# A change to a kernel

A Trainium2 kernel in raw Bass. Each change is traced through the code before it is run; then its result is given, and at the end why.

## The inputs

From the reference program:

~~~python
D_MODEL = 1024
BATCH = 1
SEQ = 2048
DEPTH = 1
CHUNK = 64
EXPAND = 2
D_MIX = EXPAND * D_MODEL
D_ATTN = D_MIX // 2
D_RET = D_MIX - D_ATTN
ATT_HEAD_DIM = 64
ATT_HEADS = D_ATTN // ATT_HEAD_DIM
ATT_KV_HEADS = 4
ATT_GROUP = ATT_HEADS // ATT_KV_HEADS
WINDOW = 128
WINDOW_CHUNKS = WINDOW // CHUNK
RET_HEADS = 8
RET_V_DIM = D_RET // RET_HEADS
RET_QK_DIM = RET_V_DIM // 2
EPS = 1e-6
SPLIT_SIZES = (
    D_ATTN,
    ATT_KV_HEADS * ATT_HEAD_DIM,
    ATT_KV_HEADS * ATT_HEAD_DIM,
    D_ATTN,
    RET_HEADS * RET_QK_DIM,
    RET_HEADS * RET_QK_DIM,
    D_RET,
    D_RET,
)
D_IN_PROJ = sum(SPLIT_SIZES)
SPLIT_POINTS = tuple(sum(SPLIT_SIZES[:i + 1]) for i in range(len(SPLIT_SIZES) - 1))
kernel_name = "hybrid_swa_retention_block"
_drawn_inputs = setup_inputs
def setup_inputs(seed: int = 0) -> dict:
    key = jax.random.key(seed)
    ks = jax.random.split(key, 8)
    f32 = jnp.float32
    x = jax.random.normal(ks[0], (BATCH, SEQ, D_MODEL), f32)
    norm_gain = 1.0 + 0.02 * jax.random.normal(ks[1], (D_MODEL,), f32)
    w_in = jax.random.normal(ks[2], (D_MODEL, D_IN_PROJ), f32) * D_MODEL ** -0.5
    q_norm_gain = 1.0 + 0.02 * jax.random.normal(ks[3], (ATT_HEAD_DIM,), f32)
    k_norm_gain = 1.0 + 0.02 * jax.random.normal(ks[4], (ATT_HEAD_DIM,), f32)
    sink_logits = 0.5 * jax.random.normal(ks[5], (ATT_HEADS,), f32)
    ret_norm_gain = 1.0 + 0.02 * jax.random.normal(ks[6], (D_RET,), f32)
    w_out = jax.random.normal(ks[7], (D_MIX, D_MODEL), f32) * D_MIX ** -0.5
    return {"x": x, "norm_gain": norm_gain, "w_in": w_in, "q_norm_gain": q_norm_gain,
            "k_norm_gain": k_norm_gain, "sink_logits": sink_logits,
            "ret_norm_gain": ret_norm_gain, "w_out": w_out}
def setup_inputs(seed=0):
    import zlib
    import numpy as np
    out = dict(_drawn_inputs(seed))
    spreads = {}
    factors = {'norm_gain': 3.077,
     'q_norm_gain': 8.0,
     'k_norm_gain': 8.0,
     'sink_logits': 8.0,
     'ret_norm_gain': 7.063}
    for name, (base, spread) in spreads.items():
        noise = np.random.default_rng([zlib.crc32(name.encode()), seed]).standard_normal(out[name].shape)
        drawn = base * np.exp(spread * noise) if base else spread * noise
        out[name] = __import__('jax').numpy.asarray(drawn.astype(out[name].dtype))
    for name, factor in factors.items():
        out[name] = (out[name] * factor).astype(out[name].dtype)
    return out
~~~

## The kernel

This version passes the check below. Parts that the changes do not touch are left out, as marked.

~~~python
from contextlib import ExitStack
import concourse.bass as bass
from concourse import mybir
F32 = mybir.dt.float32
F32R = mybir.dt.float32r
ALU = mybir.AluOpType
ACT = mybir.ActivationFunctionType
AX = mybir.AxisListType
P = 128
SEQ, DM = 2048, 1024
CHUNK = 64
HD = 64
HEADS, KVH = 16, 4
RET_HEADS, RV = 8, 128
EPS = 1e-6
BLK = 512
NB = SEQ // BLK
NT = BLK // P
KT = DM // P
NU = KVH
C_AQ, C_AK, C_AV, C_AG, C_RQ, C_RK, C_RV, C_RG = 0, 1024, 1280, 1536, 2560, 3072, 3584, 4608
D_ATTN = 1024
J_QKV, J_AG, J_RQ, J_RK, J_RVG, J_OUT, JOBS = 0, 4, 6, 7, 8, 12, 20
W_SUBS = 8
W_PANELS = 4
W_WIDTH = [384, 512, 512, 512]
W_DMAS = [3, 3, 2, 1]
STEPS = {
    3: [("TQ", 0)], 4: [("TQ", 1)], 5: [("TQ", 2), ("S", 0)], 6: [("TQ", 3), ("S", 1)],
    7: [("PT", 0), ("S", 2)], 8: [("PT", 1), ("PV", 0), ("S", 3)],
    9: [("PT", 2), ("PV", 1), ("A", 0)],
    10: [("PT", 3), ("PV", 2), ("I", 0), ("A", 1)],
    11: [("PV", 3), ("I", 1), ("A", 2)],
    12: [("MT", 0), ("I", 2), ("A", 3)],
    13: [("MT", 1)], 14: [("I", 3)], 15: [("MT", 2)], 17: [("MT", 3)],
}
X_STEPS = {14: 0, 15: 1, 18: 2, 20: 3}
STAGES = 4
CREDIT_JOB, CREDIT_ACC, CREDIT_SAVE, CREDIT_UPD, CREDIT_WL, CREDIT_STORE = JOBS, 2 * NT, 1, NT, 32, 64
def nth(n, per_unit, j):
    return n * per_unit + (j + 1)
def build(nc, x, norm_gain, w_in, q_gain, k_gain, sinks, ret_gain, w_out, c_bias0, c_bias, c_ret, c_ident, out):
    w_in_v = w_in.rearrange("(k p) n -> p k n", p=P)
    w_out_v = w_out.rearrange("(k p) n -> p k n", p=P)
    sinks_v = sinks.rearrange("(h a) -> a h", a=2)
    with ExitStack() as ctx:
        def sb(name, shape, dt=F32):
            return ctx.enter_context(nc.sbuf_tensor(name, shape, dt))
        def pb(name):
            return ctx.enter_context(nc.psum_tensor(name, [P, 512], F32))
        def sem(name):
            return ctx.enter_context(nc.semaphore(name))
# ... lines 53 to 57 left out
        mxH, mxL = sb("mxH", [P, 4, BLK], F32R), sb("mxL", [P, 4, BLK], F32R)
        gate = sb("gate", [P, 2 * BLK])
        sx = sb("sx", [P, 2 * BLK])
        th = sb("th", [P, BLK])
# ... lines 62 to 74 left out
        mixr = sb("mixr", [P, 2, P])
# ... lines 76 to 78 left out
        ss, ms, rstd = sb("ss", [P, 5]), sb("ms", [P, 5]), sb("rstd", [P, 5])
        mhalf = sb("mhalf", [P, 8])
        rqH, rqL = sb("rqH", [P, 2, BLK], F32R), sb("rqL", [P, 2, BLK], F32R)
        rkH, rkL = sb("rkH", [P, BLK], F32R), sb("rkL", [P, BLK], F32R)
        kr = sb("kr", [P, BLK])
        rv = sb("rv", [P, 2, 2, 2, RV], F32R)
        gg = sb("gg", [P, 2, 2 * RV])
        kwr, kwH, kwL = sb("kwr", [P, P]), sb("kwH", [P, P], F32R), sb("kwL", [P, P], F32R)
        amr, aH, aL = sb("amr", [P, 2 * P]), sb("aH", [P, 2 * P], F32R), sb("aL", [P, 2 * P], F32R)
        rst = sb("rst", [P, NU, RV])
        rcur, rHL = sb("rcur", [P, RV]), sb("rHL", [P, 2, RV], F32R)
        oraw, mr = sb("oraw", [P, 2, RV]), sb("mr", [P, 2, RV])
        st, mv, ve, grs = sb("st", [P, 2, 6]), sb("mv", [P, 2, 2]), sb("ve", [P, 2]), sb("grs", [P, 2])
        cret = sb("cret", [P, 513])
        cD, cwq, cwk, cg = cret[:, 0:256], cret[:, 256:384], cret[:, 384:512], cret[:, 512:513]
        gain = sb("gain", [P, 2 * RV])
# ... lines 95 to 98 left out
        jb = [pb("jb0"), pb("jb1")]
        tr, ptb, ob, ab = pb("tr"), pb("ptb"), pb("ob"), pb("ab")
        s2 = ctx.enter_context(nc.psum_tensor("s2", [P, 1024], F32))
        sbk, ro = s2[:, 0:512], s2[:, 512:1024]
        s_parts = s2[:, :].rearrange("p (c r h k) -> p c r h k", c=2, r=2, h=2)
        names = """s_ident s_gains s_mhalf s_zero s_x0 s_x1 s_xsq s_xms s_xr s_xn s_xT s_xH s_xL s_accin s_store
            s_w0 s_w1 s_w2 s_w3 s_wh s_wl s_job s_cattn s_cret s_raw s_sq s_voh s_ms s_rstd s_qn s_tq s_tqh s_tql
            s_s s_x s_nm s_exp s_pn s_pt s_pth s_ptl s_pv s_obc s_mixr s_mixh s_mixl s_agt s_gate
            s_qpr s_rqh s_rql s_rkh s_rkl s_rvt s_rvg s_kw s_kwh s_kwl s_a s_am s_ah s_al
            s_i s_rupd s_oh s_oc s_rh s_rl s_rcur s_var s_grs s_mr s_mt s_mth s_mtl s_acc s_nsink s_carin s_carry
            s_dve""".split()
        S = {name: sem(name) for name in names}
        s_x = [S["s_x0"], S["s_x1"]]
        s_w = [S["s_w0"], S["s_w1"], S["s_w2"], S["s_w3"]]
        ro_parts = ro[:, :].rearrange("p (a h e) -> p a h e", a=2, h=2)
        xbanks = ((ptb, ob), (sbk, ab))
        block = ctx.enter_context(nc.Block())
        @block.sync
        def _(sp):
            def panel(n, u, p):
                for c in range(4):
                    sp.wait_ge(S["s_wl"], nth(n, 32, 8 * (p - 1) + 2 * c + 1) + CREDIT_WL)
                    dst, done = stage[:, c], s_w[c]
                    if p < 3:
                        strips = (((0, 256, C_AQ), (256, 64, C_AK), (320, 64, C_AV)),
                                  ((0, 256, C_AG), (256, 128, C_RQ), (384, 128, C_RK)),
                                  ((0, 256, C_RV), (256, 256, C_RG)))[p]
                        for at, w, col in strips:
                            sp.dma_start(dst[:, :, at:at + w],
                                         w_in_v[:, 2 * c:2 * c + 2, bass.ds(u * w + col, w)]).then_inc(done, 16)
                    else:
                        base = (c % 2) * KT
                        sp.dma_start(dst[:, :, :], w_out_v[:, bass.ds(u * 2 + base, 2),
                                                           (c // 2) * 512:(c // 2 + 1) * 512]).then_inc(done, 16)
            def x_tile(b, t, first=False):
                if t >= 2:
                    sp.wait_ge(S["s_xT"], nth(b, 4, t - 2))
                elif not first:
                    sp.wait_ge(S[("s_tq", "s_pt")[t]], b * NU * NT)
                sp.dma_start(xbuf[t % 2], x[0, bass.ds(b * BLK + t * P, P), :]).then_inc(s_x[t % 2], 16)
            def rest(b, u, first=False, x_next=False):
                n = b * NU + u
                sp.wait_ge(S["s_carry"], n + 1)
                sp.dma_start(bias[:, 0:256], c_bias0[b, u]).then_inc(S["s_cattn"], 16)
                sp.dma_start(bias[:, 256:512], c_bias[u]).then_inc(S["s_cattn"], 16)
                for a in range(2):
                    sp.dma_start(sink[a * 64:a * 64 + 64, :],
                                 sinks_v[a, bass.ds(u * 2, 2)].partition_broadcast(64),
                                 allow_slow_non_contiguous=True).then_inc(S["s_cattn"], 16)
                sp.wait_ge(S["s_var"], 4 * n + CREDIT_UPD)
                sp.dma_start(cret[:, :], c_ret[u]).then_inc(S["s_cret"], 16)
                sp.dma_start(gain[:, :], ret_gain[bass.ds(u * 256, 256)].partition_broadcast(P)).then_inc(S["s_cret"], 16)
                panel(n, u, 1)
                if first:
                    sp.wait_ge(S["s_store"], 64 * b + 64)
                    sp.dma_start(acc[:, :, :], x[0, bass.ds(b * BLK, BLK), :].rearrange("(t p) d -> p t d", p=P)
                                 ).then_inc(S["s_accin"], 16)
# ... lines 156 to 159 left out
            def store(b):
                for t in range(NT):
                    sp.wait_ge(S["s_acc"], b * 32 + (24 + 2 * (t + 1) + CREDIT_ACC))
                    sp.dma_start(out[0, bass.ds(b * BLK + t * P, P), :], acc[:, t]).then_inc(S["s_store"], 16)
            def units(b, x_next):
                rest(b, 0, first=True)
                panel(b * NU + 1, 1, 0)
                with sp.Fori(1, NU - 1) as u:
                    rest(b, u)
                    panel(b * NU + u + 1, u + 1, 0)
                rest(b, NU - 1, x_next=x_next)
# ... lines 171 to 183 left out
            store(NB - 1)
            sp.wait_ge(S["s_store"], 64 * (NB + 1))
        @block.gpsimd
        def _(pool):
            pool.memset(mhalf[:, :], -0.5).then_inc(S["s_mhalf"], 1)
            pool.sem_inc(S["s_wl"], CREDIT_WL)
            pool.wait_ge(S["s_mhalf"], 1)
            def wl(n, p, subs):
                for s in subs:
                    pool.wait_ge(S["s_wh"], nth(n, 32, 8 * p + s))
                    w = W_WIDTH[p]
                    pool.tensor_tensor(wL[p % 2][:, s, 0:w], stage[:, s // 2, s % 2, 0:w],
                                       wH[p % 2][:, s, 0:w].bitcast(F32), ALU.subtract).then_inc(S["s_wl"], 1)
            def rpow(n, t):
                pool.wait_ge(S["s_ms"], nth(n, 4, t))
                pool.tensor_tensor(rstd[:, :], ms[:, :], mhalf[:, 0:5], ALU.pow).then_inc(S["s_rstd"], 1)
            def gpow(n, t):
                pool.wait_ge(S["s_var"], nth(n, 4, t) + CREDIT_UPD)
                pool.tensor_tensor(grs[:, :], ve[:, :], mhalf[:, 0:2], ALU.pow).then_inc(S["s_grs"], 1)
            def xpow(b, t):
                pool.wait_ge(S["s_xms"], nth(b, 4, t))
                pool.tensor_tensor(xr[:, :], xms[:, :], mhalf[:, 0:1], ALU.pow).then_inc(S["s_xr"], 1)
            def unit(b, u, nxt, x_next):
                n = b * NU + u
                rpow(n, 0); wl(n, 1, (0, 1, 2))
                rpow(n, 1); wl(n, 1, (3, 4, 5))
                rpow(n, 2); wl(n, 1, (6, 7))
                rpow(n, 3); wl(n, 2, range(8))
                wl(n, 3, range(0, 6))
                gpow(n, 0); wl(n, 3, (6, 7))
                x = lambda t: xpow(b + 1, t) if x_next else None
                w = lambda *subs: wl(n + 1, 0, subs) if nxt else None
                gpow(n, 1); x(0)
                gpow(n, 2); x(1); w(0, 1)
                gpow(n, 3); w(2, 3); w(4, 5); x(2); w(6, 7); x(3)
            for t in range(NT):
                xpow(0, t)
                wl(0, 0, (2 * t, 2 * t + 1))
            with pool.Fori(0, NB - 1) as b:
                with pool.Fori(0, NU - 1) as u:
                    unit(b, u, True, False)
                unit(b, NU - 1, True, True)
            with pool.Fori(0, NU - 1) as u:
                unit(NB - 1, u, True, False)
            unit(NB - 1, NU - 1, False, False)
        @block.scalar
        def _(act):
# ... lines 231 to 233 left out
            for half in range(2):
                rows = slice(half * HD, half * HD + HD)
                act.dma_start(qkg[rows, 0:1], q_gain.rearrange("(d o) -> d o", o=1)).then_inc(S["s_gains"], 16)
                act.dma_start(qkg[rows, 1:2], k_gain.rearrange("(d o) -> d o", o=1)).then_inc(S["s_gains"], 16)
            def wh(n, p, subs):
                for s in subs:
                    c = s // 2
                    if s == subs[0]:
                        last = {0: J_OUT - 1 - JOBS, 1: JOBS - 1 - JOBS, 2: J_AG - 1, 3: J_RK}[p]
                        act.wait_ge(S["s_job"], nth(n, JOBS, last) + CREDIT_JOB)
                    if s % 2 == 0 or s == subs[0]:
                        done = sum(W_DMAS[:p + 1])
                        act.wait_ge(s_w[c], n * (16 * sum(W_DMAS)) + 16 * done)
                    w = W_WIDTH[p]
                    act.activation(wH[p % 2][:, s, 0:w], stage[:, c, s % 2, 0:w], ACT.Copy).then_inc(S["s_wh"], 1)
            def qkv(n, t):
                act.wait_ge(S["s_job"], nth(n, JOBS, J_QKV + t) + CREDIT_JOB)
                if t >= 2:
                    act.wait_ge(S["s_qn"], nth(n, 4, t - 2))
                act.activation(raw[:, t % 2], jb[t % 2][:, 0:384], ACT.Copy).then_inc(S["s_raw"], 1)
                act.wait_ge(S["s_raw"], nth(n, 4, t))
                if t >= 1:
                    act.wait_ge(S["s_ms"], nth(n, 4, t - 1))
                act.activation(th[:, 0:320], raw[:, t % 2, 0:320], ACT.Square).then_inc(S["s_sq"], 1)
                act.activation(vodd[:, t, 0], raw[:, t % 2, 320:384], ACT.Copy).then_inc(S["s_voh"], 1)
# ... lines 259 to 266 left out
            def ag(n, i):
                act.wait_ge(S["s_job"], nth(n, JOBS, J_AG + i) + CREDIT_JOB)
                if i == 0:
                    act.wait_ge(S["s_ms"], nth(n, 4, 3))
                else:
                    act.wait_ge(S["s_gate"], nth(n, 2, 0))
                act.activation(th[:, :], jb[i % 2][:, :], ACT.Tanh, scale=0.5).then_inc(S["s_agt"], 1)
            def exps(n, t):
                act.wait_ge(S["s_nm"], nth(n, 4, t))
                for i in range(4):
                    v = sx[:, (t % 2) * 512 + i * P:(t % 2) * 512 + (i + 1) * P]
                    act.activation(v, v, ACT.Exp, bias=nm4[:, i:i + 1], accum_out=den[:, i:i + 1])
                act.activation(es[:, :], d4[:, :], ACT.Exp).then_inc(S["s_exp"], 1)
            def pth(n, t):
                act.wait_ge(S["s_pt"], nth(n, 4, t))
                if t >= 1:
                    act.wait_ge(S["s_pv"], nth(n, 4, t - 1))
                act.activation(pTH[:, :], ptb[:, :], ACT.Copy).then_inc(S["s_pth"], 1)
            def rqh(n):
                act.wait_ge(S["s_qpr"], nth(n, 1, 0))
                for a in range(2):
                    rows = slice(a * 64, a * 64 + 64)
                    i = act.activation(rqH[rows, a], th[rows, :], ACT.Copy)
                i.then_inc(S["s_rqh"], 1)
            def rk(n):
                act.wait_ge(S["s_job"], nth(n, JOBS, J_RK) + CREDIT_JOB)
                act.activation(kr[:, :], jb[1][:, :], ACT.Copy)
                act.activation(rkH[:, :], jb[1][:, :], ACT.Copy).then_inc(S["s_rkh"], 1)
            def rvg(n, t):
                act.wait_ge(S["s_job"], nth(n, JOBS, J_RVG + t) + CREDIT_JOB)
                if t >= 2:
                    act.wait_ge(S["s_i"], nth(n, 4, t - 2))
                act.activation(rv[:, t % 2, :, 0], jb[t % 2][:, 0:256].rearrange("p (a e) -> p a e", a=2), ACT.Copy)
                if t == 0:
                    act.wait_ge(S["s_rql"], nth(n, 1, 0))
                else:
                    act.wait_ge(S["s_rvg"], nth(n, 4, t - 1))
                act.activation(th[:, 0:256], jb[t % 2][:, 256:512], ACT.Tanh, scale=0.5).then_inc(S["s_rvt"], 1)
            def obcopy(n, t):
                act.wait_ge(S["s_pv"], nth(n, 4, t))
                if t >= 1:
                    act.wait_ge(S["s_mixr"], nth(n, 4, t - 1))
                act.activation(obt[:, :], ob[64:128, :], ACT.Copy).then_inc(S["s_obc"], 1)
            def mixh(n, t):
                act.wait_ge(S["s_mixr"], nth(n, 4, t))
                act.activation(mxH[:, 0:2, t * P:(t + 1) * P], mixr[:, :, :], ACT.Copy).then_inc(S["s_mixh"], 1)
            def kwh_ah(n, t):
                act.wait_ge(S["s_kw"], nth(n, 4, t))
                if t >= 1:
                    act.wait_ge(S["s_i"], nth(n, 4, t - 1))
                act.activation(kwH[:, :], kwr[:, :], ACT.Copy).then_inc(S["s_kwh"], 1)
                act.wait_ge(S["s_am"], nth(n, 4, t))
                act.activation(aH[:, :], amr[:, :], ACT.Copy).then_inc(S["s_ah"], 1)
            def rh(n, t):
                if t == 0:
                    act.wait_ge(S["s_rcur"], nth(n, 1, 0))
                else:
                    act.wait_ge(S["s_rupd"], nth(n, 4, t - 1) + CREDIT_UPD)
                act.activation(rHL[:, 0], rcur[:, :], ACT.Copy).then_inc(S["s_rh"], 1)
            def ocopy(n, t):
                act.wait_ge(S["s_i"], nth(n, 4, t))
                if t >= 1:
                    act.wait_ge(S["s_mr"], nth(n, 4, t - 1))
                act.activation(oraw[:, :, :], ro_parts[:, :, 0], ACT.Copy).then_inc(S["s_oh"], 1)
            def mth(n, t):
                act.wait_ge(S["s_mt"], nth(n, 4, t))
                act.activation(mxH[:, 2:4, t * P:(t + 1) * P], tr[:, 0:256].rearrange("p (h q) -> p h q", h=2),
                               ACT.Copy).then_inc(S["s_mth"], 1)
            def xsq(b, t, first=False):
                act.wait_ge(s_x[t % 2], b * 32 + 16 * (t // 2 + 1))
                if t >= 1:
                    act.wait_ge(S["s_xms"], nth(b, 4, t - 1))
                elif not first:
                    act.wait_ge(S["s_mixr"], b * NU * NT)
                act.activation(gate[:, :], xbuf[t % 2], ACT.Square, accum_out=xss[:, :]).then_inc(S["s_xsq"], 1)
            def xh(b, t):
                act.wait_ge(S["s_xT"], nth(b, 4, t))
                for h in range(2):
                    for k in range(4):
                        i = act.activation(hTH[:, 4 * h + k, t * P:(t + 1) * P], xbanks[t % 2][h][:, k * P:(k + 1) * P],
                                           ACT.Copy, scale=ngain[:, 4 * h + k:4 * h + k + 1])
                    i.then_inc(S["s_xH"], 1)
            def unit(b, u, nxt, x_next):
# ... lines 350 to 355 left out
                tqh(n, 1); qkv(n, 3); wh(n, 2, [0, 1])
                tqh(n, 2); ag(n, 0); wh(n, 2, [2, 3]); exps(n, 0)
                tqh(n, 3); ag(n, 1); wh(n, 2, [4, 5]); exps(n, 1)
                pth(n, 0); rqh(n); wh(n, 2, [6, 7]); exps(n, 2)
                pth(n, 1); rk(n); obcopy(n, 0); mixh(n, 0); wh(n, 3, [0, 1]); exps(n, 3); rh(n, 0)
                pth(n, 2); rvg(n, 0); obcopy(n, 1); mixh(n, 1); kwh_ah(n, 0); wh(n, 3, [2, 3])
                pth(n, 3); rvg(n, 1); rh(n, 1); kwh_ah(n, 1); ocopy(n, 0); obcopy(n, 2); mixh(n, 2); wh(n, 3, [4, 5])
                rvg(n, 2); rh(n, 2); kwh_ah(n, 2); ocopy(n, 1); obcopy(n, 3); mixh(n, 3); wh(n, 3, [6, 7])
                x(xsq, 0)
                mth(n, 0); rvg(n, 3); rh(n, 3); kwh_ah(n, 3); ocopy(n, 2); w(0, 1)
                x(xsq, 1)
                mth(n, 1); ocopy(n, 3); w(2, 3)
                x(xh, 0); mth(n, 2)
                x(xh, 1); w(4, 5); mth(n, 3)
                x(xsq, 2); w(6, 7)
                x(xsq, 3); x(xh, 2)
                x(xh, 3)
            for t in range(NT):
                xsq(0, t, first=True)
                if t == 1:
                    act.wait_ge(S["s_gains"], 80)
# ... lines 377 to 388 left out
        def _(v):
            UNIT_LINKS = 44
            link_at = [0, 0]
            def link(ins):
                ins.then_inc(S["s_dve"], 1)
                link_at[0] += 1
                v.wait_ge(S["s_dve"], link_at[1] + link_at[0])
            def sub(out, a, h):
                return v.tensor_tensor(out, a, h.bitcast(F32), ALU.subtract)
            v.memset(rst[:, :, :], 0.0).then_inc(S["s_zero"], 1)
            v.memset(rqH[:, :, :].bitcast(F32), 0.0).then_inc(S["s_zero"], 1)
            v.memset(rqL[:, :, :].bitcast(F32), 0.0).then_inc(S["s_zero"], 1)
            v.memset(kcar[:, :, :, :].bitcast(F32), 0.0).then_inc(S["s_zero"], 1)
            v.memset(vcar[:, :, :, :].bitcast(F32), 0.0).then_inc(S["s_zero"], 1)
            v.sem_inc(S["s_acc"], CREDIT_ACC)
            v.sem_inc(S["s_carry"], CREDIT_SAVE)
            v.sem_inc(S["s_rupd"], CREDIT_UPD)
            v.sem_inc(S["s_var"], CREDIT_UPD)
# ... lines 407 to 413 left out
                v.tensor_scalar(nsink[:, :], sink[:, :], -1.0, None, ALU.mult).then_inc(S["s_nsink"], 1)
# ... lines 415 to 417 left out
                v.tensor_copy(rcur[:, :], rst[:, bass.ds(u, 1)].rearrange("p o c -> p (o c)")).then_inc(S["s_rcur"], 1)
            def qkv(n, u, t):
                v.wait_ge(S["s_sq"], nth(n, 4, t))
                link(v.tensor_reduce(ss[:, :], th[:, 0:320].rearrange("p (h d) -> p h d", d=HD), AX.X, ALU.add))
                v.tensor_scalar(ms[:, :], ss[:, :], 1.0 / HD, EPS, ALU.mult, ALU.add).then_inc(S["s_ms"], 1)
                v.wait_ge(S["s_voh"], nth(n, 4, t))
                link(sub(vodd[:, t, 1], raw[:, t % 2, 320:384], vodd[:, t, 0]))
                v.tensor_copy(veven[64:128, t], vodd[0:64, t].bitcast(F32))
                if t < NT - 1:
                    v.tensor_copy(veven[0:64, t + 1], vodd[64:128, t].bitcast(F32))
                else:
                    v.tensor_copy(vcar[0:64, bass.ds(u, 1)].rearrange("p o h c -> p (o h) c"), vodd[64:128, t].bitcast(F32))
                if t >= 2:
                    v.wait_ge(S["s_tq"], nth(n, 4, t - 2))
                v.wait_ge(S["s_rstd"], nth(n, 4, t))
                v.tensor_tensor(qn[:, t % 2, 0:320].rearrange("p (h d) -> p h d", d=HD),
                                raw[:, t % 2, 0:320].rearrange("p (h d) -> p h d", d=HD),
                                rstd[:, :].unsqueeze(2).broadcast_to([P, 5, HD]), ALU.mult)
                v.tensor_tensor(qn[:, t % 2, 320:384], raw[:, t % 2, 256:320],
                                rstd[:, 4:5].broadcast_to([P, HD]), ALU.mult).then_inc(S["s_qn"], 1)
            def tql(n, t):
                v.wait_ge(S["s_tqh"], nth(n, 4, t))
                for a in range(2):
                    rows, other = slice(a * 64, a * 64 + 64), slice(64 - a * 64, 128 - a * 64)
                    v.scalar_tensor_tensor(out=qS[other, t, :, a * 64:a * 64 + 64],
                                           in0=tr[rows, 0:256].rearrange("p (c q) -> p c q", q=64),
                                           scalar=qkg[rows, 0:1], in1=qS[rows, t, :, a * 64:a * 64 + 64].bitcast(F32),
                                           op0=ALU.mult, op1=ALU.subtract)
                cols = slice(CHUNK + t * P, CHUNK + (t + 1) * P)
                v.scalar_tensor_tensor(out=kHL[:, 1, cols], in0=tr[:, 256:384], scalar=qkg[:, 1:2],
                                       in1=kHL[:, 0, cols].bitcast(F32), op0=ALU.mult, op1=ALU.subtract
                                       ).then_inc(S["s_tql"], 1)
            def part1(n, t):
                v.wait_ge(S["s_s"], nth(n, 4, t))
                if t == 0:
                    v.wait_ge(S["s_nsink"], nth(n, 1, 0))
                if t >= 2:
                    v.wait_ge(S["s_pt"], nth(n, 4, t - 2))
                xs = sx[:, (t % 2) * 512:(t % 2 + 1) * 512]
                four = lambda a: a.rearrange("p (c r k) -> p c r k", c=2, r=2)
                bt = four(bias[:, :]) if t == 0 else bias[:, 256:512].rearrange("p (r k) -> p r k", r=2
                                                                                ).unsqueeze(1).broadcast_to([P, 2, 2, P])
                link(v.scalar_tensor_tensor(out=four(xs), in0=s_parts[:, :, :, 0], scalar=HD ** -0.5, in1=bt,
                                            op0=ALU.mult, op1=ALU.add))
                v.scalar_tensor_tensor(out=four(xs), in0=s_parts[:, :, :, 1], scalar=HD ** -0.5, in1=four(xs),
                                       op0=ALU.mult, op1=ALU.add).then_inc(S["s_x"], 1)
                v.wait_ge(S["s_x"], nth(n, 4, t))
                link(v.tensor_reduce(m4[:, :], xs.rearrange("p (r k) -> p r k", k=P), AX.X, ALU.max))
                b2 = lambda a: a[:, :].unsqueeze(1).broadcast_to([P, 2, 2])
                q4 = lambda a: a[:, :].rearrange("p (c h) -> p c h", c=2)
                link(v.scalar_tensor_tensor(out=q4(nm4), in0=q4(m4), scalar=-1.0, in1=b2(nsink), op0=ALU.mult,
                                            op1=ALU.min))
                v.tensor_tensor(q4(d4), q4(nm4), b2(sink), ALU.add).then_inc(S["s_nm"], 1)
            def part2(n, t):
                v.wait_ge(S["s_exp"], nth(n, 4, t))
                link(v.tensor_tensor(den[:, :], den[:, :], es[:, :], ALU.add))
                link(v.reciprocal(rc[:, :], den[:, :]))
                xs = sx[:, (t % 2) * 512:(t % 2 + 1) * 512].rearrange("p (r k) -> p r k", k=P)
                v.scalar_tensor_tensor(out=xs, in0=xs, scalar=0.5, in1=rc[:, :].unsqueeze(2).broadcast_to([P, 4, P]),
                                       op0=ALU.mult, op1=ALU.mult).then_inc(S["s_pn"], 1)
            def agg(n, i):
                v.wait_ge(S["s_agt"], nth(n, 2, i))
                v.scalar_tensor_tensor(out=gate[:, i * 512:(i + 1) * 512], in0=th[:, :], scalar=1.0, in1=jb[i % 2][:, :],
                                       op0=ALU.add, op1=ALU.mult).then_inc(S["s_gate"], 1)
            def ptl(n, t):
                v.wait_ge(S["s_pth"], nth(n, 4, t))
                sub(pTL[:, :], ptb[:, :], pTH[:, :]).then_inc(S["s_ptl"], 1)
            def mix(n, t):
                v.wait_ge(S["s_obc"], nth(n, 4, t))
                link(v.tensor_tensor(obt[:, :], obt[:, :], ob[0:64, :], ALU.add))
                if t == 0:
                    v.wait_ge(S["s_gate"], nth(n, 2, 1))
                else:
                    v.wait_ge(S["s_mixl"], nth(n, 4, t - 1))
                for a in range(2):
                    rows = slice(a * 64, a * 64 + 64)
                    i = v.tensor_tensor(mixr[rows, :, :],
                                        obt[:, :].rearrange("p (h a q) -> p h a q", h=2, a=2)[:, :, a],
                                        gate[rows, :].rearrange("p (h s) -> p h s", h=2)[:, :, t * P:(t + 1) * P],
                                        ALU.mult)
                i.then_inc(S["s_mixr"], 1)
            def mixl(n, t):
                v.wait_ge(S["s_mixh"], nth(n, 4, t))
                sub(mxL[:, 0:2, t * P:(t + 1) * P], mixr[:, :, :], mxH[:, 0:2, t * P:(t + 1) * P]
                    ).then_inc(S["s_mixl"], 1)
            def rq_decay(n):
                v.wait_ge(S["s_job"], nth(n, JOBS, J_RQ) + CREDIT_JOB)
                v.wait_ge(S["s_cret"], 32 * n + 32)
                v.tensor_tensor(th[:, :].rearrange("p (t i) -> p t i", i=P),
                                jb[0][:, :].rearrange("p (t i) -> p t i", i=P),
                                cwq.unsqueeze(1).broadcast_to([P, NT, P]), ALU.mult).then_inc(S["s_qpr"], 1)
            def rql(n):
                v.wait_ge(S["s_rqh"], nth(n, 1, 0))
                for a in range(2):
                    rows = slice(a * 64, a * 64 + 64)
                    i = sub(rqL[rows, a], th[rows, :], rqH[rows, a])
                i.then_inc(S["s_rql"], 1)
            def rkl(n):
                v.wait_ge(S["s_rkh"], nth(n, 1, 0))
                sub(rkL[:, :], jb[1][:, :], rkH[:, :]).then_inc(S["s_rkl"], 1)
            def rvg(n, t):
                v.wait_ge(S["s_rvt"], nth(n, 4, t))
                bank, g = jb[t % 2], gg[:, t % 2]
                sub(rv[:, t % 2, :, 1], bank[:, 0:256].rearrange("p (a e) -> p a e", a=2), rv[:, t % 2, :, 0])
                if t >= 2:
                    v.wait_ge(S["s_mr"], nth(n, 4, t - 2))
                v.scalar_tensor_tensor(out=g, in0=th[:, 0:256], scalar=1.0, in1=bank[:, 256:512], op0=ALU.add,
                                       op1=ALU.mult).then_inc(S["s_rvg"], 1)
            def kw_am(n, t):
                v.wait_ge(S["s_a"], nth(n, 4, t))
                if t >= 1:
                    v.wait_ge(S["s_kwl"], nth(n, 4, t - 1))
                    v.wait_ge(S["s_al"], nth(n, 4, t - 1))
                v.tensor_tensor(kwr[:, :], ab[:, 256:384], cwk, ALU.mult).then_inc(S["s_kw"], 1)
                v.tensor_tensor(amr[:, :], ab[:, 0:256], cD, ALU.mult).then_inc(S["s_am"], 1)
            def kwl_al(n, t):
                v.wait_ge(S["s_kwh"], nth(n, 4, t))
                sub(kwL[:, :], kwr[:, :], kwH[:, :]).then_inc(S["s_kwl"], 1)
                v.wait_ge(S["s_ah"], nth(n, 4, t))
                sub(aL[:, :], amr[:, :], aH[:, :]).then_inc(S["s_al"], 1)
            def rl(n, t):
                v.wait_ge(S["s_rh"], nth(n, 4, t))
                sub(rHL[:, 1], rcur[:, :], rHL[:, 0]).then_inc(S["s_rl"], 1)
            def rupd(n, t, u=None):
                v.wait_ge(S["s_i"], nth(n, 4, t))
                for a in range(2):
                    rows = slice(a * 64, a * 64 + 64)
                    new = rcur[rows, :] if t < NT - 1 else rst[rows, bass.ds(u, 1)].rearrange("p o c -> p (o c)")
                    i = v.scalar_tensor_tensor(out=new, in0=rcur[rows, :], scalar=cg[rows, :],
                                               in1=sbk[rows, a * P:(a + 1) * P], op0=ALU.mult, op1=ALU.add)
                i.then_inc(S["s_rupd"], 1)
            def gna(n, t):
                v.wait_ge(S["s_oh"], nth(n, 4, t))
                v.tensor_tensor(oraw[:, :, :], oraw[:, :, :], ro_parts[:, :, 1], ALU.add).then_inc(S["s_oc"], 1)
                v.wait_ge(S["s_oc"], nth(n, 4, t))
                for h in range(2):
                    i = v.bn_stats(st[:, h], oraw[:, h])
                link(i)
                v.scalar_tensor_tensor(out=gg[:, t % 2], in0=gg[:, t % 2], scalar=0.5, in1=gain[:, :], op0=ALU.mult,
                                       op1=ALU.mult)
                for h in range(2):
                    i = v.bn_aggr(mv[:, h], st[:, h])
                link(i)
                v.tensor_scalar(ve[:, :], mv[:, :, 1], EPS, None, ALU.add).then_inc(S["s_var"], 1)
            def gnb(n, t):
                v.wait_ge(S["s_grs"], nth(n, 4, t))
                for h in range(2):
                    i = v.tensor_scalar(oraw[:, h], oraw[:, h], mv[:, h, 0:1], grs[:, h:h + 1], ALU.subtract, ALU.mult)
                link(i)
                if t >= 1:
                    v.wait_ge(S["s_mt"], nth(n, 4, t - 1))
                v.tensor_tensor(mr[:, :, :], oraw[:, :, :], gg[:, t % 2].rearrange("p (h e) -> p h e", h=2), ALU.mult
                                ).then_inc(S["s_mr"], 1)
            def mtl(n, t):
                v.wait_ge(S["s_mth"], nth(n, 4, t))
                sub(mxL[:, 2:4, t * P:(t + 1) * P], tr[:, 0:256].rearrange("p (h q) -> p h q", h=2),
                    mxH[:, 2:4, t * P:(t + 1) * P]).then_inc(S["s_mtl"], 1)
            def add(n, b, i):
                v.wait_ge(S["s_job"], nth(n, JOBS, J_OUT + i) + CREDIT_JOB)
                if i == 0:
                    v.wait_ge(S["s_accin"], 16 * b + 16)
                v.wait_ge(S["s_acc"], n * 8 + (i + 1))
                a = acc[:, i // 2, (i % 2) * 512:(i % 2 + 1) * 512]
                v.tensor_tensor(a, a, jb[i % 2][:, :], ALU.add).then_inc(S["s_acc"], 1)
            def xms_(b, t):
                v.wait_ge(S["s_xsq"], nth(b, 4, t))
                v.tensor_scalar(xms[:, :], xss[:, :], 1.0 / DM, EPS, ALU.mult, ALU.add).then_inc(S["s_xms"], 1)
            def xn(b, t):
                v.wait_ge(S["s_xr"], nth(b, 4, t))
                v.tensor_scalar(xbuf[t % 2], xbuf[t % 2], xr[:, 0:1], None, ALU.mult).then_inc(S["s_xn"], 1)
            def xl(b, t):
                for h in range(2):
                    v.wait_ge(S["s_xH"], nth(b, 8, 2 * t + h))
# ... lines 591 to 596 left out
            def unit(b, u, x_next):
# ... lines 598 to 601 left out
                qkv(n, u, 0)
                qkv(n, u, 1)
                tql(n, 0); qkv(n, u, 2)
                tql(n, 1); qkv(n, u, 3)
                tql(n, 2); part1(n, 0); agg(n, 0); part2(n, 0)
                tql(n, 3); part1(n, 1); agg(n, 1); part2(n, 1)
                ptl(n, 0); rq_decay(n); part1(n, 2); rql(n); part2(n, 2)
                ptl(n, 1); part1(n, 3); rkl(n); mix(n, 0); mixl(n, 0); part2(n, 3); rl(n, 0)
                ptl(n, 2); rvg(n, 0); mix(n, 1); kw_am(n, 0); mixl(n, 1); kwl_al(n, 0)
                ptl(n, 3); rvg(n, 1); rupd(n, 0); kw_am(n, 1); mix(n, 2); rl(n, 1); kwl_al(n, 1); gna(n, 0)
                mixl(n, 2); gnb(n, 0)
                rvg(n, 2); rupd(n, 1); kw_am(n, 2); mix(n, 3); rl(n, 2); kwl_al(n, 2); gna(n, 1); mixl(n, 3)
                gnb(n, 1); mtl(n, 0)
                rvg(n, 3); rupd(n, 2); kw_am(n, 3); rl(n, 3); kwl_al(n, 3); x(xms_, 0); gna(n, 2)
                v.tensor_copy(kcar[:, bass.ds(u, 1)].rearrange("p o h c -> p (o h) c"),
                              kHL[:, :, BLK:BLK + CHUNK].bitcast(F32)).then_inc(S["s_carry"], 1)
                add(n, b, 0); mtl(n, 1); gnb(n, 2); x(xn, 0); x(xms_, 1)
                add(n, b, 1); rupd(n, 3, u); gna(n, 3); x(xn, 1)
                add(n, b, 2); mtl(n, 2); gnb(n, 3); x(xl, 0)
                add(n, b, 3); x(xl, 1)
                add(n, b, 4); mtl(n, 3); x(xms_, 2)
                add(n, b, 5); x(xn, 2); x(xms_, 3)
                add(n, b, 6); x(xn, 3); x(xl, 2)
                add(n, b, 7); x(xl, 3)
                assert link_at[0] == UNIT_LINKS, link_at
            for t in range(NT):
                xms_(0, t)
                xn(0, t)
                if t >= 1:
# ... lines 631 to 640 left out
        def _(pe):
            pe.sem_inc(S["s_job"], CREDIT_JOB)
            pe.wait_ge(S["s_ident"], 16)
            def mm3(o, pairs):
                last = len(pairs) - 1
                for i, ((lh, ll), (rh_, rl_)) in enumerate(pairs):
                    pe.matmul(o, lh, rh_, start=i == 0, stop=False)
                    pe.matmul(o, lh, rl_, start=False, stop=False)
                    m = pe.matmul(o, ll, rh_, start=False, stop=i == last)
                return m
            def bank_free(n, j):
                if j < 2:
                    pe.wait_ge(S["s_acc"], n * 8 + (6 + j + 1))
                elif j < 6:
                    pe.wait_ge(S["s_raw"], nth(n, 4, j - 2))
# ... lines 656 to 661 left out
                elif j < 14:
                    pe.wait_ge(S["s_rvg"], nth(n, 4, j - 10))
                else:
                    pe.wait_ge(S["s_acc"], nth(n, 8, j - 14) + CREDIT_ACC)
            def job(n, b, j):
# ... lines 667 to 669 left out
                if j < J_OUT:
                    p = 0 if j < J_AG else 1 if j < J_RVG else 2
                    W, L = wH[p % 2], wL[p % 2]
# ... lines 673 to 713 left out
            def S_(n, t):
                pe.wait_ge(S["s_tql"], nth(n, 4, t))
                if t == 0:
                    pe.wait_ge(S["s_carin"], nth(n, 1, 0))
                else:
                    pe.wait_ge(S["s_x"], nth(n, 4, t - 1))
# ... lines 720 to 723 left out
                m.then_inc(S["s_s"], 1)
            def PT(n, t):
                pe.wait_ge(S["s_pn"], nth(n, 4, t))
                if t >= 1:
# ... lines 728 to 731 left out
                m.then_inc(S["s_pt"], 1)
            def PV(n, t):
                pe.wait_ge(S["s_ptl"], nth(n, 4, t))
                if t >= 1:
# ... lines 736 to 739 left out
                    for i, pT in enumerate((pTH, pTL)):
                        m = pe.matmul(o, v, pT[:, par * 256:(par + 1) * 256].rearrange("p (r q) -> p r q", q=64),
                                      start=i == 0, stop=i == 1)
                m.then_inc(S["s_pv"], 1)
            def A(n, t):
                if t == 0:
                    pe.wait_ge(S["s_rql"], nth(n, 1, 0))
                    pe.wait_ge(S["s_rkl"], nth(n, 1, 0))
                else:
                    pe.wait_ge(S["s_am"], nth(n, 4, t - 1))
                cols = slice(t * P, (t + 1) * P)
                pe.transpose(ab[:, 256:384], kr[:, cols], ident[:, :])
                m = mm3(ab[:, 0:256].rearrange("p (a i) -> p a i", a=2),
                        [((rkH[:, cols], rkL[:, cols]), (rqH[:, :, cols], rqL[:, :, cols]))])
                m.then_inc(S["s_a"], 1)
            def I(n, t):
                pe.wait_ge(S["s_rl"], nth(n, 4, t))
                pe.wait_ge(S["s_kwl"], nth(n, 4, t))
                pe.wait_ge(S["s_al"], nth(n, 4, t))
                pe.wait_ge(S["s_rvg"], nth(n, 4, t))
                if t >= 1:
                    pe.wait_ge(S["s_oc"], nth(n, 4, t - 1))
                cols = slice(t * P, (t + 1) * P)
                for a in range(2):
# ... lines 764 to 769 left out
                m = mm3(sbk[:, 0:256].rearrange("p (a e) -> p a e", a=2),
                        [((kwH[:, :], kwL[:, :]), (rv[:, t % 2, :, 0], rv[:, t % 2, :, 1]))])
                m.then_inc(S["s_i"], 1)
            def MT(n, t):
                pe.wait_ge(S["s_mr"], nth(n, 4, t))
                if t >= 1:
                    pe.wait_ge(S["s_mtl"], nth(n, 4, t - 1))
                for h in range(2):
                    m = pe.transpose(tr[:, h * P:(h + 1) * P], mr[:, h], ident[:, :])
                m.then_inc(S["s_mt"], 1)
            steps = {"TQ": TQ, "S": S_, "PT": PT, "PV": PV, "A": A, "I": I, "MT": MT}
            def XT(b, t):
# ... lines 782 to 806 left out
_OUT_SHAPE = (1, SEQ, DM)
def kernel(**inputs):
# ... lines 809 to 834 left out
        rows = slice(64 * a, 64 * a + 64)
# ... lines 836 to 842 left out
    args = [nc.dram_tensor(n, a.shape, F32, kind="ExternalInput").ap() for n, a in arrays.items()]
    out = nc.dram_tensor("out_dram", _OUT_SHAPE, F32, kind="ExternalOutput").ap()
# ... lines 845 to 848 left out
~~~

## The check

Each version is built for the chip and then run in the instruction-level simulator with its race detector on. The run must end, and the outputs must be finite and agree with the reference within bounds. A version can fail by a data race, a semaphore race, a deadlock, NaN or inf, wrong values, a read of memory that it has not written, or a refusal by the build. The simulator fills memory that was never written with NaN and refuses most reads of bytes that still belong to an earlier tile.

## Change 1, to the kernel above

~~~diff
--- before.py
+++ after.py
@@ -29,12 +29,12 @@
     3: [("TQ", 0)], 4: [("TQ", 1)], 5: [("TQ", 2), ("S", 0)], 6: [("TQ", 3), ("S", 1)],
     7: [("PT", 0), ("S", 2)], 8: [("PT", 1), ("PV", 0), ("S", 3)],
     9: [("PT", 2), ("PV", 1), ("A", 0)],
-    10: [("PT", 3), ("PV", 2), ("I", 0), ("A", 1)],
-    11: [("PV", 3), ("I", 1), ("A", 2)],
-    12: [("MT", 0), ("I", 2), ("A", 3)],
-    13: [("MT", 1)], 14: [("I", 3)], 15: [("MT", 2)], 17: [("MT", 3)],
+    10: [("I", 0), ("A", 1), ("PV", 2)],
+    11: [("PT", 3), ("I", 1), ("A", 2)],
+    12: [("PV", 3), ("MT", 0), ("A", 3)],
+    13: [("I", 2)], 14: [("MT", 1)], 15: [("I", 3)], 16: [("MT", 2)], 18: [("MT", 3)],
 }
-X_STEPS = {14: 0, 15: 1, 18: 2, 20: 3}
+X_STEPS = {15: 0, 16: 1, 19: 2, 20: 3}
 STAGES = 4
 CREDIT_JOB, CREDIT_ACC, CREDIT_SAVE, CREDIT_UPD, CREDIT_WL, CREDIT_STORE = JOBS, 2 * NT, 1, NT, 32, 64
 def nth(n, per_unit, j):
@@ -105,7 +105,7 @@
             s_w0 s_w1 s_w2 s_w3 s_wh s_wl s_job s_cattn s_cret s_raw s_sq s_voh s_ms s_rstd s_qn s_tq s_tqh s_tql
             s_s s_x s_nm s_exp s_pn s_pt s_pth s_ptl s_pv s_obc s_mixr s_mixh s_mixl s_agt s_gate
             s_qpr s_rqh s_rql s_rkh s_rkl s_rvt s_rvg s_kw s_kwh s_kwl s_a s_am s_ah s_al
-            s_i s_rupd s_oh s_oc s_rh s_rl s_rcur s_var s_grs s_mr s_mt s_mth s_mtl s_acc s_nsink s_carin s_carry
+            s_i s_rupd s_oh s_oc s_ggm s_rh s_rl s_rcur s_var s_grs s_mr s_mt s_mth s_mtl s_acc s_nsink s_carin s_carry
             s_dve""".split()
         S = {name: sem(name) for name in names}
         s_x = [S["s_x0"], S["s_x1"]]
@@ -146,6 +146,7 @@
                                  sinks_v[a, bass.ds(u * 2, 2)].partition_broadcast(64),
                                  allow_slow_non_contiguous=True).then_inc(S["s_cattn"], 16)
                 sp.wait_ge(S["s_var"], 4 * n + CREDIT_UPD)
+                sp.wait_ge(S["s_ggm"], 4 * n + CREDIT_UPD)
                 sp.dma_start(cret[:, :], c_ret[u]).then_inc(S["s_cret"], 16)
                 sp.dma_start(gain[:, :], ret_gain[bass.ds(u * 256, 256)].partition_broadcast(P)).then_inc(S["s_cret"], 16)
                 panel(n, u, 1)
@@ -187,6 +188,7 @@
         def _(pool):
             pool.memset(mhalf[:, :], -0.5).then_inc(S["s_mhalf"], 1)
             pool.sem_inc(S["s_wl"], CREDIT_WL)
+            pool.sem_inc(S["s_ggm"], CREDIT_UPD)
             pool.wait_ge(S["s_mhalf"], 1)
             def wl(n, p, subs):
                 for s in subs:
@@ -197,6 +199,24 @@
             def rpow(n, t):
                 pool.wait_ge(S["s_ms"], nth(n, 4, t))
                 pool.tensor_tensor(rstd[:, :], ms[:, :], mhalf[:, 0:5], ALU.pow).then_inc(S["s_rstd"], 1)
+            def rql(n):
+                pool.wait_ge(S["s_wl"], nth(n, 32, 21) + CREDIT_WL)
+                pool.wait_ge(S["s_rqh"], nth(n, 1, 0))
+                for a in range(2):
+                    rows = slice(a * 64, a * 64 + 64)
+                    pool.tensor_tensor(rqL[rows, a], th[rows, :], rqH[rows, a].bitcast(F32), ALU.subtract
+                                       ).then_inc(S["s_rql"], 1)
+                    pool.wait_ge(S["s_rql"], nth(n, 2, a))
+            def mixl(n, t):
+                pool.wait_ge(S["s_mixh"], nth(n, 4, t))
+                cols = slice(t * P, (t + 1) * P)
+                pool.tensor_tensor(mxL[:, 0:2, cols], mixr[:, :, :], mxH[:, 0:2, cols].bitcast(F32), ALU.subtract
+                                   ).then_inc(S["s_mixl"], 1)
+            def ggm(n, t):
+                pool.wait_ge(S["s_rvg"], nth(n, 4, t))
+                if t == 0:
+                    pool.wait_ge(S["s_cret"], 32 * n + 32)
+                pool.tensor_tensor(gg[:, t % 2], gg[:, t % 2], gain[:, :], ALU.mult).then_inc(S["s_ggm"], 1)
             def gpow(n, t):
                 pool.wait_ge(S["s_var"], nth(n, 4, t) + CREDIT_UPD)
                 pool.tensor_tensor(grs[:, :], ve[:, :], mhalf[:, 0:2], ALU.pow).then_inc(S["s_grs"], 1)
@@ -208,9 +228,10 @@
                 rpow(n, 0); wl(n, 1, (0, 1, 2))
                 rpow(n, 1); wl(n, 1, (3, 4, 5))
                 rpow(n, 2); wl(n, 1, (6, 7))
-                rpow(n, 3); wl(n, 2, range(8))
-                wl(n, 3, range(0, 6))
-                gpow(n, 0); wl(n, 3, (6, 7))
+                rpow(n, 3); wl(n, 2, range(6)); rql(n)
+                wl(n, 2, (6, 7)); mixl(n, 0); wl(n, 3, (0, 1)); ggm(n, 0); mixl(n, 1)
+                wl(n, 3, (2, 3)); ggm(n, 1); gpow(n, 0); wl(n, 3, (4, 5)); mixl(n, 2); ggm(n, 2)
+                wl(n, 3, (6, 7)); ggm(n, 3); mixl(n, 3)
                 x = lambda t: xpow(b + 1, t) if x_next else None
                 w = lambda *subs: wl(n + 1, 0, subs) if nxt else None
                 gpow(n, 1); x(0)
@@ -298,7 +319,7 @@
                     act.wait_ge(S["s_i"], nth(n, 4, t - 2))
                 act.activation(rv[:, t % 2, :, 0], jb[t % 2][:, 0:256].rearrange("p (a e) -> p a e", a=2), ACT.Copy)
                 if t == 0:
-                    act.wait_ge(S["s_rql"], nth(n, 1, 0))
+                    act.wait_ge(S["s_rql"], nth(n, 2, 1))
                 else:
                     act.wait_ge(S["s_rvg"], nth(n, 4, t - 1))
                 act.activation(th[:, 0:256], jb[t % 2][:, 256:512], ACT.Tanh, scale=0.5).then_inc(S["s_rvt"], 1)
@@ -359,15 +380,13 @@
                 pth(n, 0); rqh(n); wh(n, 2, [6, 7]); exps(n, 2)
                 pth(n, 1); rk(n); obcopy(n, 0); mixh(n, 0); wh(n, 3, [0, 1]); exps(n, 3); rh(n, 0)
                 pth(n, 2); rvg(n, 0); obcopy(n, 1); mixh(n, 1); kwh_ah(n, 0); wh(n, 3, [2, 3])
-                pth(n, 3); rvg(n, 1); rh(n, 1); kwh_ah(n, 1); ocopy(n, 0); obcopy(n, 2); mixh(n, 2); wh(n, 3, [4, 5])
-                rvg(n, 2); rh(n, 2); kwh_ah(n, 2); ocopy(n, 1); obcopy(n, 3); mixh(n, 3); wh(n, 3, [6, 7])
-                x(xsq, 0)
-                mth(n, 0); rvg(n, 3); rh(n, 3); kwh_ah(n, 3); ocopy(n, 2); w(0, 1)
-                x(xsq, 1)
-                mth(n, 1); ocopy(n, 3); w(2, 3)
-                x(xh, 0); mth(n, 2)
-                x(xh, 1); w(4, 5); mth(n, 3)
-                x(xsq, 2); w(6, 7)
+                rvg(n, 1); rh(n, 1); kwh_ah(n, 1); obcopy(n, 2); ocopy(n, 0); mixh(n, 2); wh(n, 3, [4, 5])
+                pth(n, 3); rvg(n, 2); rh(n, 2); kwh_ah(n, 2); ocopy(n, 1); wh(n, 3, [6, 7])
+                obcopy(n, 3); mth(n, 0); rvg(n, 3); mixh(n, 3)
+                x(xsq, 0); rh(n, 3); kwh_ah(n, 3); ocopy(n, 2); x(xsq, 1)
+                mth(n, 1); w(0, 1)
+                ocopy(n, 3); w(2, 3); x(xh, 0); mth(n, 2)
+                x(xh, 1); w(4, 5); x(xsq, 2); w(6, 7); mth(n, 3)
                 x(xsq, 3); x(xh, 2)
                 x(xh, 3)
             for t in range(NT):
@@ -496,22 +515,12 @@
                                         gate[rows, :].rearrange("p (h s) -> p h s", h=2)[:, :, t * P:(t + 1) * P],
                                         ALU.mult)
                 i.then_inc(S["s_mixr"], 1)
-            def mixl(n, t):
-                v.wait_ge(S["s_mixh"], nth(n, 4, t))
-                sub(mxL[:, 0:2, t * P:(t + 1) * P], mixr[:, :, :], mxH[:, 0:2, t * P:(t + 1) * P]
-                    ).then_inc(S["s_mixl"], 1)
             def rq_decay(n):
                 v.wait_ge(S["s_job"], nth(n, JOBS, J_RQ) + CREDIT_JOB)
                 v.wait_ge(S["s_cret"], 32 * n + 32)
                 v.tensor_tensor(th[:, :].rearrange("p (t i) -> p t i", i=P),
                                 jb[0][:, :].rearrange("p (t i) -> p t i", i=P),
                                 cwq.unsqueeze(1).broadcast_to([P, NT, P]), ALU.mult).then_inc(S["s_qpr"], 1)
-            def rql(n):
-                v.wait_ge(S["s_rqh"], nth(n, 1, 0))
-                for a in range(2):
-                    rows = slice(a * 64, a * 64 + 64)
-                    i = sub(rqL[rows, a], th[rows, :], rqH[rows, a])
-                i.then_inc(S["s_rql"], 1)
             def rkl(n):
                 v.wait_ge(S["s_rkh"], nth(n, 1, 0))
                 sub(rkL[:, :], jb[1][:, :], rkH[:, :]).then_inc(S["s_rkl"], 1)
@@ -553,14 +562,14 @@
                 for h in range(2):
                     i = v.bn_stats(st[:, h], oraw[:, h])
                 link(i)
-                v.scalar_tensor_tensor(out=gg[:, t % 2], in0=gg[:, t % 2], scalar=0.5, in1=gain[:, :], op0=ALU.mult,
-                                       op1=ALU.mult)
+            def gnv(n, t):
                 for h in range(2):
                     i = v.bn_aggr(mv[:, h], st[:, h])
                 link(i)
-                v.tensor_scalar(ve[:, :], mv[:, :, 1], EPS, None, ALU.add).then_inc(S["s_var"], 1)
+                v.tensor_scalar(ve[:, :], mv[:, :, 1], 4.0, 4.0 * EPS, ALU.mult, ALU.add).then_inc(S["s_var"], 1)
             def gnb(n, t):
                 v.wait_ge(S["s_grs"], nth(n, 4, t))
+                v.wait_ge(S["s_ggm"], nth(n, 4, t) + CREDIT_UPD)
                 for h in range(2):
                     i = v.tensor_scalar(oraw[:, h], oraw[:, h], mv[:, h, 0:1], grs[:, h:h + 1], ALU.subtract, ALU.mult)
                 link(i)
@@ -605,23 +614,21 @@
                 tql(n, 1); qkv(n, u, 3)
                 tql(n, 2); part1(n, 0); agg(n, 0); part2(n, 0)
                 tql(n, 3); part1(n, 1); agg(n, 1); part2(n, 1)
-                ptl(n, 0); rq_decay(n); part1(n, 2); rql(n); part2(n, 2)
-                ptl(n, 1); part1(n, 3); rkl(n); mix(n, 0); mixl(n, 0); part2(n, 3); rl(n, 0)
-                ptl(n, 2); rvg(n, 0); mix(n, 1); kw_am(n, 0); mixl(n, 1); kwl_al(n, 0)
-                ptl(n, 3); rvg(n, 1); rupd(n, 0); kw_am(n, 1); mix(n, 2); rl(n, 1); kwl_al(n, 1); gna(n, 0)
-                mixl(n, 2); gnb(n, 0)
-                rvg(n, 2); rupd(n, 1); kw_am(n, 2); mix(n, 3); rl(n, 2); kwl_al(n, 2); gna(n, 1); mixl(n, 3)
-                gnb(n, 1); mtl(n, 0)
-                rvg(n, 3); rupd(n, 2); kw_am(n, 3); rl(n, 3); kwl_al(n, 3); x(xms_, 0); gna(n, 2)
+                ptl(n, 0); rq_decay(n); part1(n, 2); part2(n, 2)
+                ptl(n, 1); part1(n, 3); rkl(n); mix(n, 0); part2(n, 3); rl(n, 0)
+                ptl(n, 2); rvg(n, 0); mix(n, 1); kw_am(n, 0); kwl_al(n, 0)
+                rvg(n, 1); rupd(n, 0); kw_am(n, 1); rl(n, 1); kwl_al(n, 1); mix(n, 2); gna(n, 0)
+                ptl(n, 3); gnv(n, 0); rvg(n, 2); rupd(n, 1); kw_am(n, 2); gnb(n, 0); rl(n, 2); kwl_al(n, 2); gna(n, 1)
+                rvg(n, 3); gnv(n, 1); mix(n, 3); kw_am(n, 3); gnb(n, 1); mtl(n, 0)
                 v.tensor_copy(kcar[:, bass.ds(u, 1)].rearrange("p o h c -> p (o h) c"),
                               kHL[:, :, BLK:BLK + CHUNK].bitcast(F32)).then_inc(S["s_carry"], 1)
-                add(n, b, 0); mtl(n, 1); gnb(n, 2); x(xn, 0); x(xms_, 1)
-                add(n, b, 1); rupd(n, 3, u); gna(n, 3); x(xn, 1)
-                add(n, b, 2); mtl(n, 2); gnb(n, 3); x(xl, 0)
-                add(n, b, 3); x(xl, 1)
-                add(n, b, 4); mtl(n, 3); x(xms_, 2)
+                rupd(n, 2); add(n, b, 0); rl(n, 3); kwl_al(n, 3); x(xms_, 0); gna(n, 2)
+                add(n, b, 1); gnv(n, 2); x(xn, 0); x(xms_, 1); mtl(n, 1)
+                add(n, b, 2); gnb(n, 2); rupd(n, 3, u); gna(n, 3); x(xn, 1)
+                add(n, b, 3); gnv(n, 3); mtl(n, 2); x(xl, 0)
+                add(n, b, 4); gnb(n, 3); x(xms_, 2); x(xl, 1)
                 add(n, b, 5); x(xn, 2); x(xms_, 3)
-                add(n, b, 6); x(xn, 3); x(xl, 2)
+                add(n, b, 6); mtl(n, 3); x(xn, 3); x(xl, 2)
                 add(n, b, 7); x(xl, 3)
                 assert link_at[0] == UNIT_LINKS, link_at
             for t in range(NT):
@@ -743,7 +750,7 @@
                 m.then_inc(S["s_pv"], 1)
             def A(n, t):
                 if t == 0:
-                    pe.wait_ge(S["s_rql"], nth(n, 1, 0))
+                    pe.wait_ge(S["s_rql"], nth(n, 2, 1))
                     pe.wait_ge(S["s_rkl"], nth(n, 1, 0))
                 else:
                     pe.wait_ge(S["s_am"], nth(n, 4, t - 1))
~~~

### Trace

1. The diff, hunk by hunk.
- `STEPS`/`X_STEPS`: PE order of I, A, PV, PT, MT and XT (banks s2, ab, ptb, ob, tr).
- Names: new semaphore `s_ggm`.
- SP `rest`: extra wait on `s_ggm` before `cret` and `gain` are reloaded.
- Pool start: credit of 4 on `s_ggm`.
- Pool: new `rql` (rqL, th, rqH, `s_rql`, now two increments a unit), `mixl` (mxL, mixr, mxH) and `ggm` (gg, gain).
- Pool `unit`: places these calls among wl and gpow.
- ACT `rvg`: waits `s_rql` at `nth(n, 2, 1)`.
- ACT `unit`: later rows reordered.
- DVE: `mixl` and `rql` removed; the gg product leaves `gna`; `gna` is split into `gna` and `gnv`; ve is scaled by 4; `gnb` waits `s_ggm`.
- DVE `unit`: rows reordered.
- PE `A`: new `s_rql` count.

2. Scaling. Old gg was ((tanh+1)·g)·0.5·gain; new gg is ((tanh+1)·g)·gain. `ve` becomes 4·var + 4·EPS, so `grs = ve^-0.5` is half of the old value. The product in `mr` is the same.

3. Does the link count still equal `UNIT_LINKS = 44`? Per tile: qkv 2, part1 3, part2 2, mix 1, gna 1 (bn_stats), gnv 1 (bn_aggr), gnb 1, which is 11. Four tiles give 44, so the assert holds. The removed `rql` and `mixl` used no link.

4. `s_ggm` counts. The credit is 4, and each unit adds 4. SP at n=0 waits for 4, met by the credit; at n=1 for 8, met after ggm(0,3). `gnb(n,t)` waits 4n+t+1+4. Only Pool increments it. The gain overwrite is therefore held until every Pool read of gain in the previous unit.

5. Pool `rql`. Its first wait is 32n+22+32, which its own wl (panel 2, sub 5) meets. In the loop a=0 waits 2n+1 and a=1 waits 2n+2. Both printed consumers wait for 2n+2. th is next written by ACT `rvg(n,0)`, after that wait. Operands are SBUF only, legal for Pool, and input and output rows are the same partitions. Does the rqL write race with PE's A reads of the previous unit? `s_rqh` follows `s_qpr`, which DVE issues after gna(n-1,3), which followed `s_i`; that is after every A.

6. Pool `mixl` against the next `mix(n+1,0)` on DVE, which waits only `s_gate` and `s_obc` at t=0. Is mixr overwritten while Pool reads it? Pool runs mixl(n,3) before gpow(n,1), and DVE `gnb(n,1)` waits on `s_grs` of that gpow. The Trainium skill lets Q7 cores drift apart between Pool instructions, but an instruction completes only when all eight cores have finished it, and each core takes its share in order. The order holds.

7. DVE small buffers. The order is gna0, gnv0, gnb0, gna1, gnv1, gnb1, and so on. st is rewritten by gna(t+1) after gnv(t)'s link; mv and ve are rewritten by gnv(t+1) after gnb(t), which waited on `s_grs`. No overlap.

8. Progress, unit n=0, by hand on all engines. DVE row `ptl(n, 0); rq_decay(n); part1(n, 2); part2(n, 2)`: ACT gives pth0, then rqh, then exps2; Pool's rql needs only `s_rqh`. It goes on. Row with ptl1: mix0 needs obcopy0, part2(3) needs exps3, which follows mixh0; mix0 comes before part2(3), so it goes on. Row with ptl2: rvg0 needs ACT rvg0, which needs `s_rql` = 2, present; mix1 needs `s_mixl` ≥ 1 from Pool, reached after wl(2,(6,7)).

9. Row `rvg(n, 1); rupd(n, 0); kw_am(n, 1); rl(n, 1); kwl_al(n, 1); mix(n, 2); gna(n, 0)`. I0 at PE step 10 has rl0, kwl0, al0 and rvg0; A1 has `s_am` ≥ 1; PV2 has ptl2. ACT reaches rh1, kwh_ah1, obcopy2 and ocopy0. mix2 needs `s_mixl` ≥ 2: Pool does ggm0 (`s_rvg` ≥ 1, `s_cret` ≥ 32) and then mixl1. gna0 runs.

10. Next row: `ptl(n, 3); gnv(n, 0); rvg(n, 2); rupd(n, 1); kw_am(n, 2); gnb(n, 0); ...`. ptl3 needs pth3, which needs PT3 at step 11 and `s_pv` ≥ 3; both come. gnv0 raises `s_var` to 5. Then DVE `rvg(n, 2)` waits `s_rvt` ≥ 3: ACT rvg2 has job 10, `s_i` ≥ 1 and `s_rvg` ≥ 2, so this is met. Inside it the unchanged lines follow: `if t >= 2:` / `v.wait_ge(S["s_mr"], nth(n, 4, t - 2))`. At n=0, t=2 this is `s_mr` ≥ 1.

11. Who raises `s_mr`? The only printed increment is the end of `gnb`: `v.tensor_tensor(mr[:, :, :], ...).then_inc(S["s_mr"], 1)`. That is on DVE itself, and gnb(n,0) now stands three calls after rvg(n,2) in the same stream. DVE waits in program order, so it cannot reach gnb0. In the old order `mixl(n, 2); gnb(n, 0)` was the row before `rvg(n, 2); ...`, so the value was already there.

12. Could an initial credit on `s_mr` meet it? The printed credits go to s_job, s_acc, s_carry, s_rupd, s_var, s_wl and s_ggm. ACT `ocopy` (`nth(n, 4, t - 1)`) and PE `MT` (`nth(n, 4, t)`) wait on `s_mr` with no credit term; with a credit, MT(0) would not wait for mr at all. A few DVE setup lines are left out, but a credit there would contradict these counts, and the diff adds none.

13. The same fault recurs: `rvg(n, 3); gnv(n, 1); mix(n, 3); kw_am(n, 3); gnb(n, 1)` has rvg3 wait for `s_mr` ≥ 4n+2, raised by gnb1 later in its own row. The wait is real protection, since rvg(2) overwrites gg[:, 0], which gnb(0) still has to read.

14. What stalls behind it: `s_rvg` stays at 2, so PE job 12 (`j < 14` waits for `s_rvg` ≥ 3, the entry for j-10 = 2) stops, Pool stops at ggm(n,2), ACT's `rh(n, 2)` lacks `s_rupd`, and SP follows. No engine can raise `s_mr`.

15. The left-out parts (job, bank_free, XT and the SP tail) were not needed: the cycle lies within printed DVE lines. The remaining place (XT banks) comes after the stall. Weighing: scaling, counts and the Pool moves hold; the self-wait on DVE is certain on every schedule, in the first unit, before any output is stored. The forecast is a hang.

Verdict before the run: it deadlocks (chance of passing: 3 in 100).

### Result

The version deadlocked.

~~~text
DeadlockException: Deadlock detected!
simulate(): machine quiescent with 22 timeline(s) still parked — deadlock:
  core 0 I-1272: parked on SemWait { wait: SyncWait { sync_type: semaphore, id: 154, ant_name: Some("s_rvg"), wait_mode: sem_ge_reg, wait_value: None, wait_reg: Some("Pool_tmp_1166") }, receive_overhead_ns: 35 }
  core 0 I-197: parked on SemWait { wait: SyncWait { sync_type: semaphore, id: 120, ant_name: Some("s_wl"), wait_mode: sem_ge_reg, wait_value: None, wait_reg: Some("SP_tmp_194") }, receive_overhead_ns: 0 }
  core 0 I-2166: parked on SemWait { wait: SyncWait { sync_type: semaphore, id: 163, ant_name: Some("s_rupd"), wait_mode: sem_ge_reg, wait_value: None, wait_reg: Some("Activation_tmp_2163") }, receive_overhead_ns: 8 }
  core 0 I-3553: parked on SemWait { wait: SyncWait { sync_type: semaphore, id: 172, ant_name: Some("s_mr"), wait_mode: sem_ge_reg, wait_value: None, wait_reg: Some("DVE_tmp_3255") }, receive_overhead_ns: 7 }
  core 0 I-5860: parked on SemWait { wait: SyncWait { sync_type: semaphore, id: 172, ant_name: Some("s_mr"), wait_mode: sem_ge_reg, wait_value: None, wait_reg: Some("PE_tmp_5403") }, receive_overhead_ns: 29 }
[cut]
~~~

## Trying a fix

Steps 10, 11 and 13 found it: I-3553 is DVE's own wait on `s_mr`; the Pool, ACT and PE waits follow. `gnb` must precede `rvg`, and `gpow(n, 1)` must precede `ggm(n, 3)`. Likewise `mtl(n, 3)` must precede `add(n, b, 6)`, whose tile `i // 2` is 3.

~~~diff
--- before.py
+++ after.py
@@ -232,8 +232,8 @@
                 wl(n, 2, (6, 7)); mixl(n, 0); wl(n, 3, (0, 1)); ggm(n, 0); mixl(n, 1)
                 wl(n, 3, (2, 3)); ggm(n, 1); gpow(n, 0); wl(n, 3, (4, 5)); mixl(n, 2); ggm(n, 2)
-                wl(n, 3, (6, 7)); ggm(n, 3); mixl(n, 3)
+                wl(n, 3, (6, 7)); gpow(n, 1); ggm(n, 3); mixl(n, 3)
                 x = lambda t: xpow(b + 1, t) if x_next else None
                 w = lambda *subs: wl(n + 1, 0, subs) if nxt else None
-                gpow(n, 1); x(0)
+                x(0)
                 gpow(n, 2); x(1); w(0, 1)
                 gpow(n, 3); w(2, 3); w(4, 5); x(2); w(6, 7); x(3)
@@ -619,6 +619,6 @@
                 ptl(n, 2); rvg(n, 0); mix(n, 1); kw_am(n, 0); kwl_al(n, 0)
                 rvg(n, 1); rupd(n, 0); kw_am(n, 1); rl(n, 1); kwl_al(n, 1); mix(n, 2); gna(n, 0)
-                ptl(n, 3); gnv(n, 0); rvg(n, 2); rupd(n, 1); kw_am(n, 2); gnb(n, 0); rl(n, 2); kwl_al(n, 2); gna(n, 1)
-                rvg(n, 3); gnv(n, 1); mix(n, 3); kw_am(n, 3); gnb(n, 1); mtl(n, 0)
+                ptl(n, 3); gnv(n, 0); gnb(n, 0); rvg(n, 2); rupd(n, 1); kw_am(n, 2); rl(n, 2); kwl_al(n, 2); gna(n, 1)
+                gnv(n, 1); gnb(n, 1); rvg(n, 3); mix(n, 3); kw_am(n, 3); mtl(n, 0)
                 v.tensor_copy(kcar[:, bass.ds(u, 1)].rearrange("p o h c -> p (o h) c"),
                               kHL[:, :, BLK:BLK + CHUNK].bitcast(F32)).then_inc(S["s_carry"], 1)
@@ -629,5 +629,5 @@
                 add(n, b, 4); gnb(n, 3); x(xms_, 2); x(xl, 1)
                 add(n, b, 5); x(xn, 2); x(xms_, 3)
-                add(n, b, 6); mtl(n, 3); x(xn, 3); x(xl, 2)
+                mtl(n, 3); add(n, b, 6); x(xn, 3); x(xl, 2)
                 add(n, b, 7); x(xl, 3)
                 assert link_at[0] == UNIT_LINKS, link_at
~~~

`gnb(n, 0)` needs `gpow(n, 0)`, already ahead of `ggm(n, 2)`; `gnb(n, 1)` needs `MT(n, 0)` and the moved `gpow(n, 1)`, neither waiting for `rvg(n, 3)`. Both `s_mr` waits are then met. The 44 links stay, and `gnb(n, 2)` now orders `mixl(n, 3)` before the next unit's `mix`. Unprinted waits in `job` and `XT`, and a race behind the stall, remain the risk; a pass is more likely than not. Chance of passing: 77 in 100.

The patched version passed the check.

The run confirms that these three hunks together end the deadlock; it was not run on a chip. The patch cures the fault: both `s_mr` waits stay, and two-slot `gg` reuse stays guarded. It gives up running `rvg(n, 2)` and `rvg(n, 3)` ahead of `gnb(n, 0)` and `gnb(n, 1)`. "`gnb` must precede `rvg`" holds only for two slots and tile t - 2. The `mtl(n, 3)` hunk guessed at left-out `job` lines and is unproven alone.

## Why change 1 failed

An in-order stream cannot pass a wait whose only increment it issues later; the wait in `rvg` and the increment that ends `gnb` give the rule here. Before the change, `mixl(n, 2); gnb(n, 0)` was the row before `rvg(n, 2)`, and `gnb(n, 1)` stood in the row before `rvg(n, 3)`, so each count was already there. A chip would hang too.

The trace in hindsight. The forecast was right; steps 10 and 11 decided it. False: step 14, "PE job 12 (`j < 14` waits for `s_rvg` ≥ 3 ...) stops". The message has PE parked on `s_mr`, likely in `MT(n, 0)`; that part leaned on the partly unseen `bank_free` and `job`. Step 12's doubt about an unseen credit on `s_mr` is settled by the hang. Step 13's second fault was not reached in that run. It also closes through Pool, where `gpow(n, 1)` stood behind `ggm(n, 3)`, which waits for `rvg(n, 3)`; the patched version moves `gpow(n, 1)` ahead of `ggm(n, 3)` and `gnb(n, 1)` ahead of `rvg(n, 3)`. So step 15's "the Pool moves hold" is false as well: with only the DVE rows mended, that Pool order would still deadlock. The link count of 44 and the `s_ggm` and `s_rql` counts recount correctly.

To carry over. When calls are reordered within one engine's stream, list every wait inside each moved call and inside each call that it was moved past, and check that the increment which the wait needs is not issued later by that same stream, directly or through another engine. A two-slot buffer allows the producer to run two tiles ahead of the consumer's release and no further.
